# A change to a kernel

A Trainium2 kernel in raw Bass. Each change is traced through the code before it is run; then its result is given, and at the end why.

## The inputs

From the reference program:

~~~python
D_MODEL = 1024
BATCH = 1
SEQ = 256
DEPTH = 1
D_MIX = D_MODEL
ATTN_HEADS = 8
HEAD_DIM = 64
D_ATTN = ATTN_HEADS * HEAD_DIM
CONV_GROUPS = 8
D_CONV = D_MIX - D_ATTN
CONV_WIDTH = 3
IDX_HEADS = 8
IDX_DIM = 64
MAX_TOPK = 256
Q_BLOCK = 128
PEER_HEADS = 8
PEER_KEYS = 128
PEER_EXPERTS = PEER_KEYS * PEER_KEYS
PEER_HALF = 128
PEER_QDIM = 2 * PEER_HALF
PEER_TOPK = 16
EPS = 1e-6
SPLITS = [D_ATTN, D_ATTN, D_ATTN, D_CONV, D_CONV, D_CONV, IDX_HEADS * IDX_DIM, IDX_DIM, IDX_HEADS]
D_IN = sum(SPLITS)
DEPTH_2 = 2
N_Q_HEADS = 8
N_KV_HEADS = 2
ATTN_WIDTH = N_Q_HEADS * HEAD_DIM
KV_WIDTH = N_KV_HEADS * HEAD_DIM
WINDOW = 128
ATTN_BLOCK = 128
GMLP_GROUPS = 4
GMLP_GROUP_DIM = 128
GMLP_WIDTH = GMLP_GROUPS * GMLP_GROUP_DIM
CHUNK = 128
SPLITS_2 = (ATTN_WIDTH, KV_WIDTH, KV_WIDTH, ATTN_WIDTH,
          GMLP_WIDTH, GMLP_WIDTH, GMLP_WIDTH, D_MODEL, D_MODEL)
IN_WIDTH = sum(SPLITS_2)
ALPHA = (2 * DEPTH_2) ** 0.25
BETA = (8 * DEPTH_2) ** -0.25
LN_EPS = 1e-5
def setup_inputs(seed=0):
    out = dict(first_inputs(seed))
    for name, value in second_inputs(seed + 1).items():
        if name != "x":
            out[name + "_2"] = value
    return out
def setup_inputs(seed=0):
    import zlib
    import numpy as np
    out = dict(_drawn_inputs(seed))
    spreads = {}
    factors = {'norm2_w': 3.552,
     'q_norm_w': 8.0,
     'k_norm_w': 8.0,
     'conv_b': 8.0,
     'attn_out_norm_w': 4.049,
     'conv_out_norm_w': 4.512,
     'b_in_2': 8.0,
     'attn_sinks_2': 58.396,
     'gmlp_ln_g_2': 64.0,
     'gmlp_ln_b_2': 64.0,
     'b_spatial_2': 29.177,
     'b_out_2': 3.041}
    for name, (base, spread) in spreads.items():
        noise = np.random.default_rng([zlib.crc32(name.encode()), seed]).standard_normal(out[name].shape)
        drawn = base * np.exp(spread * noise) if base else spread * noise
        out[name] = __import__('jax').numpy.asarray(drawn.astype(out[name].dtype))
    for name, factor in factors.items():
        out[name] = (out[name] * factor).astype(out[name].dtype)
    return out
~~~

## The kernel

This version passes the check below. Parts that the changes do not touch are left out, as marked.

~~~python
from collections import namedtuple
from contextlib import ExitStack
import concourse.bass as bass
from concourse import mybir
ALU = mybir.AluOpType
ACT = mybir.ActivationFunctionType
AX = mybir.AxisListType.X
F32 = mybir.dt.float32
F32R = mybir.dt.float32r
I32 = mybir.dt.int32
U32 = mybir.dt.uint32
P = 128
# ... lines 13 to 15 left out
KC = D // P
# ... lines 17 to 33 left out
SLOTS, LOW_SLOTS = 14, 8
PAIRS = SLOTS - LOW_SLOTS
AHEAD = 2
EXPERTS = 4
N1W, N2W, B_ADA, CONV_W, CONV_B, ATT_W, CNV_W, Q_W, K_W, COLS = 0, 8, 16, 64, 76, 80, 84, 88, 89, 90
BQ, BK, BV, BUG, BZG, BZA, LCOLS = 0, 4, 5, 6, 10, 14, 18
GROUP_ROW = 512
def halves(name, n=512, chunks=KC, width=256):
    return [(name, at, min(width, n - at), chunks) for at in range(0, n, width)]
UNITS_1 = halves("iq") + [("idx", 0, 136, KC)]
for name in ("q", "k", "v", "cc", "cx", "cb"):
    UNITS_1 += halves(name)
UNITS_1 += halves("out", D)
MIX_UNITS = len(UNITS_1)
def queries_of(h):
    return ("wq", h * 2 * KEYS, 2 * KEYS, KC)
def keys_of(h):
    return ("sub", h * 2 * KEYS, 4 * KEYS, 1)
for h in range(0, EXPERT_HEADS, 2):
    UNITS_1 += [queries_of(h)] + ([queries_of(1)] if h == 0 else []) + [keys_of(h)] + ([queries_of(h + 1)] if h else [])
def columns_of(name, n):
    return [("columns", name, at, 0) for at in range(0, n, 2 * P)]
def rows_of(name, n, chunks):
    return [("rows", name, at, k) for at in range(0, n, 512) for k in range(0, chunks, 4)]
UNITS_2 = rows_of("vg", 512, KC) + columns_of("q", 512) + columns_of("kv", 2 * P) + columns_of("ug", 512) + columns_of("zg", 512) + \
    columns_of("za", 512) + rows_of("ga", D, KC) + rows_of("gg", D, KC) + rows_of("ba", D, HC) + rows_of("bg", D, HC) + rows_of("out", D, KC)
N1, N2 = len(UNITS_1), len(UNITS_2)
Piece = namedtuple("Piece", "unit column chunks place")
def pieces(units):
    out, place = [], 0
    for n, (name, at, width, chunks) in enumerate(units, BATCH):
        for j in range(width // P):
            out.append(Piece(n, j * P, chunks, place))
# ... lines 67 to 73 stand in the diff
assert len(LO_1) == len(PIECES_1)
def ada_column(n):
    return n if n >= 2 * KC else n // 2 + (KC if n % 2 == 0 else 0)
def raw_turn(n):
    return n - (n > OWN_UNIT)
def raw_unit(turn):
    return turn + (turn >= OWN_UNIT)
def starts(units):
    at = [0]
    for _, _, width, chunks in units:
        at.append(at[-1] + width * chunks)
    return at
AT_1 = starts(UNITS_1)
GROUP = 4
Use = namedtuple("Use", "name pieces tile owner")
def uses_of_layer():
    out, piece = [], 0
    def columns(name, n, owner="a"):
        nonlocal piece
        for _ in range(n):
            out.append(Use(name, (piece, piece + 1), None, owner))
            piece += 2
    def rows(name, n, chunks):
        nonlocal piece
        for _ in range(n):
            out.extend(Use(name, tuple(range(piece, piece + chunks // 2)), t, "d") for t in range(NT))
            piece += chunks // 2
    rows("vg", 1, KC)
    columns("q", 2)
    columns("kv", 1)
    columns("ug", 1)
    out.append(Use("vt", (), None, "a"))
    columns("ug", 1, "d")
# ... lines 107 to 158 left out
        self.eng, self.sem, self.n = eng, sem, 0
    def mark(self, ins):
        self.n += 1
        ins.then_inc(self.sem, 1)
    def wait(self, back=0):
        self.eng.wait_ge(self.sem, self.n - back)
    def link(self, ins):
        self.mark(ins)
        self.wait()
def build(nc, a, out):
    ctx = ExitStack()
    with ctx:
        def sb(name, shape, dt=F32):
            return ctx.enter_context(nc.sbuf_tensor(name, shape, dt))
        def sem(name):
            return ctx.enter_context(nc.semaphore(name))
        wring = sb("wring", [P, RING, WUNIT])
        with ExitStack() as rounded_parts:
            whi, wlo = [rounded_parts.enter_context(nc.sbuf_tensor(n, [P, PRING, WPIECE], F32R)) for n in ("whi", "wlo")]
            xh, xl, yh, yl = [rounded_parts.enter_context(nc.sbuf_tensor(n, [P, KC, T], F32R)) for n in ("xh", "xl", "yh", "yl")]
        low_pairs = sb("low_pairs", [P, LOW_SLOTS, 2 * D])
        SPARE_AT = 7936
        with ExitStack() as spare_stack:
            spare_stack.enter_context(nc.sbuf_tensor("to_spare", [P, SPARE_AT], F32))
            spare_parts = spare_stack.enter_context(nc.sbuf_tensor("spare_parts", [P, 4, WPIECE], F32R))
        rows = sb("rows", [P, PAIRS, 2 * D])
        xT = sb("xT", [P, KC, T])
        hT = sb("hT", [P, KC, T])
        work = sb("work", [P, 8192])
        wsT = sb("wsT", [P, LAYERS * 4, P])
        pq = sb("pq", [P, 2, 2, T])
        sink = sb("sink", [P, LAYERS, HEADS])
        cols = sb("cols", [P, COLS])
# ... lines 192 to 197 stand in the diff
        mean = sb("mean", [P, P])
        blk = sb("blk", [P, P])
        rstd = sb("rstd", [P, T])
        smax = sb("smax", [P, NT, HEADS])
        ssum = sb("ssum", [P, NT, HEADS])
        ssink = sb("ssink", [P, NT, HEADS])
        warm = sb("warm", [P, 1])
        ystat = sb("ystat", [P, NT, 2])
        top8 = sb("top8", [P, NT, 8])
        bn = sb("bn", [P, NT, 6])
        mv = sb("mv", [P, NT, 2])
        bn2 = sb("bn2", [P, NT, 2, 6])
        mv2 = sb("mv2", [P, NT, 2])
        flat = rows[:, :, :].rearrange("p r d -> p (r d)")
        class Area:
            def __init__(self, ap, at=0):
                self.ap, self.at = ap, at
            def take(self, n):
                self.at += n
                assert self.at <= self.ap.shape[1]
                return self.ap[:, self.at - n:self.at]
        r1 = Area(flat)
        ada = r1.take(ADA_RING * D).rearrange("p (s d) -> p s d", s=ADA_RING)
        p_buf = [r1.take(HEADS * P), r1.take(HEADS * T)]
        pt_buf = [r1.take(HEADS * P), r1.take(HEADS * T)]
        cbc = r1.take(D)
        y_place = Area(low_pairs[:, 6:, :].rearrange("p s d -> p (s d)"))
        sq = y_place.take(KC * T).rearrange("p (c t) -> p c t", t=T)
        cc = y_place.take(HC * T).rearrange("p (c t) -> p c t", t=T)
        ytok = y_place.take(NT * 512).rearrange("p (n f) -> p n f", n=NT)
        w1 = Area(work[:, :])
        iqT = w1.take(HC * T).rearrange("p (c t) -> p c t", t=T)
        ikT = w1.take(T)
# ... lines 231 to 257 left out
        expert = [w3.take(PICKS).bitcast(I32) for _ in range(EXPERTS)]
        negtop = w3.take(1)
        gate = [w3.take(PICKS) for _ in range(EXPERTS)]
        gate_sum = [w3.take(1) for _ in range(EXPERTS)]
        gate_inv = [w3.take(1) for _ in range(EXPERTS)]
        dots = [w3.take(PICKS) for _ in range(2)]
        act_dots = [w3.take(PICKS) for _ in range(2)]
        weight = [w3.take(PICKS) for _ in range(2)]
        assert w3.at <= 4096
        count16 = sb("count16", [P, PICKS], I32)
# ... lines 268 to 306 left out
        aux = ctx.enter_context(nc.psum_tensor("aux", [P, 6, 512], F32))
        peer_sum = [aux[:, 2 + 2 * t:4 + 2 * t, :].rearrange("p b n -> p (b n)") for t in range(NT)]
        h2_tok = [pj[:, :, :].rearrange("p b n -> p (b n)"), aux[:, 0:2, :].rearrange("p b n -> p (b n)")]
        x_loaded, c_loaded, cols_loaded, par_loaded = sem("x_loaded"), sem("c_loaded"), sem("cols_loaded"), sem("par_loaded")
        w_loaded, own_unit_loaded = [sem(f"w_loaded{s}") for s in range(RING)], sem("own_unit_loaded")
        ada_loaded = [sem(f"ada_loaded{s}") for s in range(ADA_RING)]
        ada_used = sem("ada_used")
        last_ada_loaded, last_ada_used = sem("last_ada_loaded"), sem("last_ada_used")
        pool_chain, dve_chain, act_chain = sem("pool_chain"), sem("dve_chain"), sem("act_chain")
        const_ready = sem("const_ready")
# ... lines 317 to 319 left out
        mod_ready = sem("mod_ready")
# ... lines 321 to 374 left out
        def chunk_out(m, width=T):
            b, j, _, _ = SEATS_1[m]
# ... lines 377 to 380 left out
        def done(units, token_major):
            n, out = 0, []
            for name, at, width, _ in units:
# ... lines 384 to 394 left out
        def bank_free(pe, m):
            b, j, first, _ = SEATS_1[m]
# ... lines 397 to 507 left out
        def _(sp):
            sp.dma_start(xT[:, :, :], a["xT"].rearrange("c p t -> p c t")).then_inc(x_loaded, 16)
            def load_ada(n):
                if n >= ADA_RING:
                    sp.wait_ge(ada_used, n - ADA_RING + 1)
# ... lines 513 to 571 left out
                        if l + 1 < LAYERS:
                            sp.wait_ge(x0_taken, 2 * NT)
                            sp.wait_ge(vn_ready, l * NT + NT)
                            load_rows(late_rows, "late_rows", l + 1, late_rows_loaded)
                    if unit - RING >= N1:
                        was, q = divmod(unit - RING - N1, N2)
                        wait_lo(sp, was, 2 * q)
                        wait_lo(sp, was, 2 * q + 1)
                    s = raw_turn(unit) % RING
                    sp.dma_start(wring[:, s, :], a["w2"][l, n]).then_inc(w_loaded[s], 16)
            for t in range(NT):
                for c in range(2):
                    sp.wait_ge(x_normed, (LAYERS - 1) * 2 * NT + 2 * t + c + 1)
                    sp.dma_start(out[tile_of(t), half(c)], res[:, t, half(c)]).then_inc(stored, 16)
            sp.wait_ge(stored, 16 * 2 * NT)
        @block.gpsimd
        def _(pool):
            chain = Chain(pool, pool_chain)
            pool.memset(eps[:, 0:1], RMS_EPS).then_inc(const_ready, 1)
            pool.memset(eps[:, 1:2], LN_EPS).then_inc(const_ready, 1)
            pool.memset(ones[:, :], 1.0).then_inc(const_ready, 1)
            pool.memset(mean[:, :], 1.0 / D).then_inc(const_ready, 1)
            chain.link(pool.memset(ident[:, :], 0.0))
            pool.affine_select(out=ident[:, :], in_=ident[:, :], compare_op=ALU.not_equal, fill=1.0, base=0,
                               pattern=[[-1, P]], channel_multiplier=1).then_inc(const_ready, 1)
            chain.link(pool.memset(blk[:, :], 1.0))
            pool.affine_select(out=blk[:, 0:DH], in_=blk[:, 0:DH], compare_op=ALU.is_ge, fill=0.0, base=DH - 1,
                               pattern=[[0, DH]], channel_multiplier=-1).then_inc(const_ready, 1)
            pool.affine_select(out=blk[:, DH:], in_=blk[:, DH:], compare_op=ALU.is_ge, fill=0.0, base=-DH,
                               pattern=[[0, DH]], channel_multiplier=1).then_inc(const_ready, 1)
            pool.iota(count16[:, :], pattern=[[1, PICKS]], base=0, channel_multiplier=0).then_inc(const_ready, 1)
            pool.memset(u[:, :, 0:2], 0.0).then_inc(const_ready, 1)
            for t in range(NT):
# ... lines 605 to 616 stand in the diff
            pool.affine_select(out=wsT[:, :, :], in_=wsT[:, :, :], compare_op=ALU.is_ge, fill=0.0, base=0,
                               pattern=[[0, LAYERS * 4], [1, P]], channel_multiplier=-1).then_inc(const_ready, 1)
            base = 4 + 2 + 4 + 4 + NT
            for c in range(HC):
                pool.wait_ge(taken_act, base + 4 + c + 1)
                pool.tensor_tensor(u[:, c, 2:], u[:, c, 2:], cc[:, c, :], ALU.mult).then_inc(u_ready, 1)
            for g in range(NT * EXPERT_HEADS):
                pool.wait_ge(routed, g + 1)
                for j in range(PICKS):
                    n = g * PICKS + j
                    if n == LAST_ADA_SLOT:
                        pool.wait_ge(last_ada_used, KC)
                    if n >= SLOTS:
                        pool.wait_ge(pair_used, n - SLOTS + 1)
                    pool.indirect_dma_start(
                        out=pair(n), out_offset=None, in_=a["peer_uv"],
                        in_offset=bass.IndirectOffsetOnAxis(ap=expert[g % EXPERTS][:, j:j + 1], axis=0)) \
                        .then_inc(pair_loaded[n % SLOTS], 16)
            pool.iota(distance, pattern=[[-1, T]], base=P, channel_multiplier=1).then_inc(bias_iota, 1)
            pool.wait_ge(bias_lin, HEADS)
            chain.link(pool.affine_select(out=bias8[:, :, :], in_=bias8[:, :, :], compare_op=ALU.is_ge, fill=MASKED,
                                          base=P, pattern=[[0, HEADS], [-1, T]], channel_multiplier=1))
            pool.affine_select(out=bias8[:, :, :], in_=bias8[:, :, :], compare_op=ALU.is_ge, fill=MASKED,
                               base=-1, pattern=[[0, HEADS], [1, T]], channel_multiplier=-1).then_inc(bias_ready, 1)
            for l in range(1, LAYERS):
                pool.wait_ge(late_rows_loaded, 16 * (l + 1))
                pool.wait_ge(x_normed, l * 2 * NT)
                for t in range(NT):
                    pool.wait_ge(x_turned, (l - 1) * 2 * NT + 2 * t + 2)
                    chain.link(pool.tensor_scalar(res[:, t, :], res[:, t, :], ALPHA, None, ALU.mult))
                    pool.tensor_tensor(res[:, t, :], res[:, t, :], out_row, ALU.add).then_inc(residual, 1)
        @block.scalar
        def _(act):
            chain = Chain(act, act_chain)
            act.dma_start(cbc, a["c"].partition_broadcast(P).rearrange("p o d -> p (o d)")).then_inc(c_loaded, 16)
# ... lines 652 to 659 stand in the diff
            act.wait_ge(sums, 1)
            nc.scalar.activation(rstd[:, :], aux[:, 0, 0:T], ACT.Sqrt, bias=eps[:, 0:1], scale=1.0 / D).then_inc(std_ready, 1)
            rounded = [0]
            def round_to(n):
                for k in range(rounded[0], n):
# ... lines 665 to 672 stand in the diff
            round_to(2)
            act.dma_start(wsT[:, :, :], a["wsT"].rearrange("g s t -> s g t")).then_inc(par_loaded, 16)
            act.dma_start(sink[:, :, :].rearrange("p l h -> p (l h)"),
                          a["sink"].partition_broadcast(P).rearrange("p o d -> p (o d)")).then_inc(par_loaded, 16)
            act.dma_start(lcol[:, :, :], a["lcol"]).then_inc(par_loaded, 16)
            taken = [0]
            def take(dst, width=T, sq_to=None):
                m = taken[0]
                taken[0] += 1
                chunk_wait(act, m)
                if sq_to is not None:
                    nc.scalar.activation(sq_to, chunk_out(m, width), ACT.Square).then_inc(qk_sq, 1)
                nc.scalar.copy(dst, chunk_out(m, width)).then_inc(taken_act, 1)
            for c in range(4):
                take(iqT[:, c, :])
            take(ikT)
            take(iw[:, :, :].rearrange("p n h -> p (n h)"), width=NT * HEADS)
            round_to(3)
            for b in range(6):
                act.wait_ge(idx_raw, b + 1)
                dst = relu[0][:, b * 512:(b + 1) * 512] if b < 2 else relu[1][:, (b - 2) * 512:(b - 1) * 512]
                nc.scalar.activation(dst, aux[:, b, :], ACT.Relu).then_inc(idx_relu, 1)
            round_to(4)
            for c in range(4):
                take(qn[:, c, :], sq_to=sq[:, c, :])
                if c % 2:
                    round_to(c + 5)
            for c in range(4):
                take(kn[:, c, :], sq_to=sq[:, 4 + c, :])
                if c % 2:
                    round_to(c + 9)
            def qk_root(n):
                for b in range(2):
                    act.wait_ge(qk_sum, 2 * n + b + 1)
                    nc.scalar.activation(sq[:, 4 * n + 2 * b:4 * n + 2 * b + 2, :].rearrange("p c t -> p (c t)"),
                                         aux[:, 2 * n + b, :], ACT.Sqrt, bias=eps[:, 0:1], scale=1.0 / DH).then_inc(qk_std, 1)
# ... lines 709 to 717 left out
            def exps(s, buf, t, l=None):
                act.wait_ge(s["negmax"], at(l, NT, t + 1))
                for h in range(HEADS):
                    nc.scalar.activation(probs(buf, t, h), probs(buf, t, h), ACT.Exp, bias=smax[:, t, h:h + 1],
# ... lines 722 to 745 left out
            for t in range(NT):
                act.wait_ge(att1["y_sq"], t + 1)
                nc.scalar.activation(ystat[:, t, 1:2], ystat[:, t, 0:1], ACT.Sqrt, bias=eps[:, 0:1], scale=1.0 / 512) \
                    .then_inc(att1["y_std"], 1)
            act.wait_ge(conv_sum, 1)
            nc.scalar.activation(rstd[:, :], aux[:, 4, 0:T], ACT.Sqrt, bias=eps[:, 0:1], scale=1.0 / 512).then_inc(conv_std, 1)
            for t in range(NT):
                ts = slice(t * P, (t + 1) * P)
                act.wait_ge(att1["y_turned"], t + 1)
                for c in range(HC):
                    nc.scalar.activation(yaT[:, c, ts], aux[:, 2 + t, c * P:(c + 1) * P], ACT.Copy,
                                         scale=cols[:, ATT_W + c:ATT_W + c + 1]).then_inc(att1["y_done"], 1)
# ... lines 758 to 772 left out
            for t, ts in enumerate(halves_):
                act.wait_ge(sums, 2 + t)
                nc.scalar.activation(rstd[:, ts], aux[:, 2 + t, 0:P], ACT.Sqrt, bias=eps[:, 0:1], scale=1.0 / D).then_inc(std_ready, 1)
            def shift(t):
                for c in range(KC):
                    act.wait_ge(h_scaled, (1 + t) * KC + c + 1)
                    h = hT[:, c, halves_[t]]
                    nc.scalar.activation(h, h, ACT.Identity, bias=mod[:, 3 * KC + c:3 * KC + c + 1]).then_inc(h_ready, 1)
# ... lines 781 to 799 left out
            def gate_exps(g):
                act.wait_ge(routed, g + 1)
                nc.scalar.activation(gate[g % EXPERTS], top, ACT.Exp, bias=negtop, accum_out=gate_sum[g % EXPERTS]).then_inc(gate_exp, 1)
# ... lines 803 to 811 left out
            for g in range(NT * EXPERT_HEADS):
                for k, (first, size) in enumerate(groups_of(g)):
# ... lines 814 to 817 left out
                    for j in range(first, first + size):
                        if g:
                            act.wait_ge(pair_used, (g - 1) * PICKS + j + 1)
                        nc.scalar.activation(diag[:, j, :], ident[:, :], ACT.Copy, scale=weight[g % 2][:, j:j + 1]).then_inc(diag_ready, 1)
# ... lines 822 to 838 left out
            for l in range(LAYERS):
                def col(n):
                    return lcol[:, l, n:n + 1]
                def take_pair(u, dst, func, bias):
                    wait_filled(act, l, u)
                    nc.scalar.activation(dst[0], bank(u)[:, 0:T], func, bias=col(bias[0]))
                    nc.scalar.activation(dst[1], bank(u)[:, T:], func, bias=col(bias[1])).then_inc(emptied["a"], 1)
                def take_columns(name, i, dst, func, bias):
                    take_pair(use(name, i), [dst[:, 2 * i + j, :] for j in range(2)], func, [bias + 2 * i + j for j in range(2)])
# ... lines 848 to 861 left out
                take_columns("q", 0, qT, ACT.Identity, BQ)
                layer_hi(act, l, 8, 9)
                take_columns("q", 1, qT, ACT.Identity, BQ)
                layer_hi(act, l, 10, 11)
                take_pair(use("kv"), [kT, vT], ACT.Identity, [BK, BV])
# ... lines 867 to 887 left out
                for t in range(NT):
                    act.wait_ge(vn_stat, l * NT + (t + 1))
                    nc.scalar.activation(mv[:, t, 1:2], mv[:, t, 1:2], ACT.Sqrt, bias=eps[:, 1:2]).then_inc(vn_std, 1)
# ... lines 891 to 917 left out
                for t in range(NT):
                    act.wait_ge(ln_stat, l * NT + t + 1)
                    nc.scalar.activation(mv2[:, t, 1:2], mv2[:, t, 1:2], ACT.Sqrt, bias=eps[:, 1:2]).then_inc(ln_std, 1)
# ... lines 921 to 927 left out
        def _(pe):
            mm = nc.tensor.matmul
# ... lines 930 to 937 left out
            def by_parts(o, w, x, start=True, stop=True):
                mm(o, w[0], x[0], start=start, stop=False)
                mm(o, w[0], x[1], start=False, stop=False)
                return mm(o, w[1], x[0], start=False, stop=stop)
            def input_parts(ready, count):
                seen = set()
                def chunk_parts(k):
                    if k not in seen:
                        pe.wait_ge(ready, count(k))
                        seen.add(k)
                    return xh[:, k, :], xl[:, k, :]
                return chunk_parts
            def whole(x, n, between=None, done=1):
                for _ in range(n):
                    hi, lo = parts(next_pieces(1))
                    chunks = hi.shape[1]
                    m = chunk[0]
                    chunk[0] += 1
                    bank_free(pe, m)
                    for k in range(chunks):
                        ins = by_parts(chunk_out(m), (hi[:, k, :], lo[:, k, :]), x(k), k == 0, k == chunks - 1)
                        if between:
                            between(k)
                    ins.then_inc(proj, done)
            def token_major(x):
                m = chunk[0]
                chunk[0] += NT
                for half_ in range(2):
                    w = part_pairs(next_pieces(2))
                    for t in range(NT):
                        if half_ == 0:
                            bank_free(pe, m + t)
                        o = chunk_out(m + t, 512)[:, half_ * 256:half_ * 256 + 256]
                        for k in range(KC):
                            ins = by_parts(o.rearrange("p (s n) -> p s n", s=2), [z[:, tile_of(t)] for z in x(k)], w(k),
                                           k == 0, k == KC - 1)
                        if half_ == 1:
                            ins.then_inc(proj, 1)
            def keep_busy(n, b):
                pe.wait_ge(const_ready, 12)
# ... lines 978 to 983 stand in the diff
            ins.then_inc(sums, 1)
            h_in = input_parts(h_split, lambda k: k + 1)
            def warm_up(n):
                for _ in range(n):
                    mm(aux[:, 1, 0:T], ident[:, :], xT[:, 0, :], start=True, stop=True)
            def first_products(k, n):
                pe.wait_ge(h_ready, k + 1)
                w_wait(pe, n)
                w, m = w_slot(n), 2 * n
                for j in range(1 if n == 2 else 2):
                    ins = mm(chunk_out(m + j), w[:, k, j * P:(j + 1) * P], hT[:, k, :], start=(k == 0 and j == 0), stop=(k == KC - 1),
                             skip_group_check=True)
                    if k == KC - 1 and n < 2:
                        ins.then_inc(proj, 1)
                if n == 2:
                    for t in range(NT):
                        ins = mm(chunk_out(m + 1)[:, t * HEADS:(t + 1) * HEADS], hT[:, k, tile_of(t)], w[:, k, P:P + HEADS], start=False, stop=(k == KC - 1),
# ... lines 1001 to 1013 stand in the diff
                for n in range(BATCH):
                    first_products(k, n)
            chunk[0] = BATCH_PIECES + 1
            whole(h_in, 1)
            pe.wait_ge(taken_act, 6)
            for t in range(NT):
                for h in range(HEADS):
                    r = slice(64 * (h // 4), 64 * (h // 4) + 64)
                    ins = mm(logit_bank(t, h), iqT[r, h % 4, t * P:(t + 1) * P], ikT[r, 0:(t + 1) * P], start=True, stop=True)
                    if h % (4 >> t) == (4 >> t) - 1:
                        ins.then_inc(idx_raw, 1)
            whole(h_in, 3)
            whole(h_in, 4)
            def qk_sums(n):
                pe.wait_ge(qk_sq, 4 * n + 4)
                pe.wait_ge(idx_relu, 2 + 2 * n)
                for b in range(2):
                    mm(aux[:, 2 * n + b, :], blk[:, :], sq[:, 4 * n + 2 * b:4 * n + 2 * b + 2, :].rearrange("p c t -> p (c t)"),
                       start=True, stop=True).then_inc(qk_sum, 1)
            qk_sums(0)
            token_major(h_in)
            qk_sums(1)
            whole(h_in, 4)
            def logits(s, q, k, l=None):
                for t in range(NT):
                    for h in range(HEADS):
                        ins = mm(logit_bank(t, h), q(h, t), k(h, (t + 1) * P), start=True, stop=True)
                        if h % (4 >> t) == (4 >> t) - 1:
                            ins.then_inc(s["logits"], 1)
            def turn_p(s, buf, l=None):
                for t in range(NT):
                    pe.wait_ge(s["probs"], at(l, NT * HEADS, (t + 1) * HEADS))
                    for k in range(t + 1):
                        for h in range(HEADS):
                            b = 2 * t + 2 * k + h // 4
                            ins = nc.tensor.transpose(aux[:, b, (h % 4) * P:(h % 4 + 1) * P], probs(buf, t, h)[:, k * P:(k + 1) * P], ident[:, :])
                            if h % 4 == 3:
                                ins.then_inc(s["p_turned"], 1)
            def sum_v(s, buf, v, l=None):
                for t in range(NT):
                    pe.wait_ge(s["p_out"], at(l, 6, 2 if t == 0 else 6))
                    for h in range(HEADS):
                        for k in range(t + 1):
                            ins = mm(aux[:, t, h * DH:(h + 1) * DH], probs_T(buf, t, k)[:, h, :], v(h, k), start=(k == 0), stop=(k == t))
                    ins.then_inc(s["summed"], 1)
            def turn_y(s, y, l=None):
                for t in range(NT):
                    pe.wait_ge(s["y_ready"], at(l, NT, t + 1))
                    for c in range(HC):
                        ins = nc.tensor.transpose(aux[:, 2 + t, c * P:(c + 1) * P], y[:, t, c * P:(c + 1) * P], ident[:, :])
# ... lines 1064 to 1072 left out
            for c in range(HC):
                pe.wait_ge(conv_sq, c + 1)
                ins = mm(aux[:, 4, 0:T], ones[:, :], sq[:, c, :], start=(c == 0), stop=(c == HC - 1))
# ... lines 1076 to 1079 left out
            for c in range(0, KC + 2, 2):
                if c < KC:
                    whole(mixed_in, 2)
                for k in range(max(c - 2, 0), c):
                    for t in range(NT):
                        pe.wait_ge(squares, KC + k + 1 if k < KC - 1 else 2 * KC + t)
                        ins = mm(aux[:, 2 + t, 0:P], ones[:, :], sq[:, k, t * P:(t + 1) * P], start=(k == 0), stop=(k == KC - 1))
                        if k == KC - 1:
                            ins.then_inc(sums, 1)
            def turn_h2(t):
                for c in range(KC):
                    ins = nc.tensor.transpose(h2_tok[t][:, c * P:(c + 1) * P], hT[:, c, t * P:(t + 1) * P], ident[:, :])
                ins.then_inc(h2_turned, 1)
            def score_query(h):
# ... lines 1094 to 1097 left out
                for s in range(2):
                    if h:
                        pe.wait_ge(queries_out, 2 * h + s - 1)
                    for k in range(KC):
                        ins = mm(aux[:, 4 + s, ts], w[:, k, s * P:(s + 1) * P], hT[:, k, ts], start=(k == 0), stop=(k == KC - 1))
                    ins.then_inc(queries, 1)
            def score_keys(h):
# ... lines 1105 to 1110 left out
                for t in range(1 if h == 0 else 0, NT):
                    for s in range(2):
                        ins = mm(aux[:, h % 2, (2 * t + s) * KEYS:(2 * t + s + 1) * KEYS], pq[:, h % 2, s, t * P:(t + 1) * P],
                                 w[:, 0, (2 * (h % 2) + s) * KEYS:(2 * (h % 2) + s + 1) * KEYS], start=True, stop=True)
                ins.then_inc(expert_scores, 1)
            def sum_pair(t, n):
                pe.wait_ge(diag_ready, n + 1)
                for c in range(KC):
                    ins = mm(peer_sum[t][:, c * P:(c + 1) * P], pair(n)[:, D + c * P:D + (c + 1) * P], diag[:, n % PICKS, :],
                             start=(n % (EXPERT_HEADS * PICKS) == 0 and c % 4 == 0), stop=False, skip_group_check=True)
                ins.then_inc(pair_used, 1)
            def early_scores_of_head_0():
                w_wait(pe, UNITS_1.index(queries_of(0)))
                w = w_slot(UNITS_1.index(queries_of(0)))
                for s in range(2):
                    for k in range(KC):
                        if s == 0:
                            pe.wait_ge(h_ready, KC + k + 1)
                        ins = mm(aux[:, 4 + s, 0:P], w[:, k, s * P:(s + 1) * P], hT[:, k, 0:P], start=(k == 0), stop=(k == KC - 1))
# ... lines 1130 to 1132 left out
                for s in range(2):
                    pe.wait_ge(early_query_out, s + 1)
                    ins = mm(aux[:, 0, s * KEYS:(s + 1) * KEYS], pq[:, 0, s, 0:P], w_slot(n)[:, 0, s * KEYS:(s + 1) * KEYS], start=True, stop=True)
# ... lines 1136 to 1140 left out
            def rows_pass(l, u, hi, lo, ready, at_=None, last_piece_behind=None):
                ts, last = tile_of(USES[u].tile), 2 * len(USES[u].pieces) - 1
                for i, p in enumerate(USES[u].pieces):
# ... lines 1144 to 1151 left out
                    for j in range(2):
# ... lines 1153 to 1155 left out
                        mm(bank(u), hi[:, k, ts], w_hi_[:, j, :], start=(k == 0), stop=False)
                        mm(bank(u), lo[:, k, ts], w_hi_[:, j, :], start=False, stop=False)
                        ins = mm(bank(u), hi[:, k, ts], w_lo_[:, j, :], start=False, stop=(k == last))
# ... lines 1159 to 1184 left out
            pe.wait_ge(const_ready, 12)
            for l in range(LAYERS):
# ... lines 1187 to 1206 left out
                def turn_quarter(src, t, c, b):
                    for q in range(4):
                        ins = nc.tensor.transpose(aux[:, b, q * P:(q + 1) * P], src[:, t, (4 * c + q) * P:(4 * c + q + 1) * P], ident[:, :])
# ... lines 1210 to 1224 left out
                if l == 0:
                    for t in range(NT):
                        for c in range(2):
                            for q in range(4):
                                ins = nc.tensor.transpose(aux[:, 2 * t + c, q * P:(q + 1) * P], xT[:, 4 * c + q, tile_of(t)], ident[:, :])
# ... lines 1230 to 1234 left out
                for t in range(NT):
                    ins = nc.tensor.transpose(bank(use("vt"))[:, tile_of(t)], vT[:, tile_of(t)], ident[:, :])
# ... lines 1237 to 1250 left out
                for t in range(NT):
                    pe.wait_ge(vn_ready, l * NT + (t + 1))
                    for g in range(4):
                        ins = mm(aux[:, 4 + t, g * P:(g + 1) * P], vg[:, t, g * P:(g + 1) * P], wsT[:, l * 4 + g, :], start=True, stop=True)
# ... lines 1255 to 1276 left out
        def _(dve):
            v = nc.vector
            chain = Chain(dve, dve_chain)
            def ada_dots(lo, hi):
                for n in range(lo, hi):
                    dve.wait_ge(ada_loaded[n % ADA_RING], 16 * (n // ADA_RING + 1))
                    tile = ada[:, n % ADA_RING, :]
                    v.tensor_tensor_reduce(tile, tile, cbc, 1.0, 0.0, ALU.mult, ALU.add,
                                           mod[:, ada_column(n):ada_column(n) + 1]).then_inc(ada_used, 1)
            def ada_bias(lo, hi):
                dve.wait_ge(ada_used, hi)
                chain.link(v.tensor_tensor(mod[:, lo:hi], mod[:, lo:hi], cols[:, B_ADA + lo:B_ADA + hi], ALU.add))
            def last_ada_tiles():
                dve.wait_ge(last_ada_loaded, 16)
                for c in range(KC):
                    tile = last_ada[:, c, :]
                    v.tensor_tensor_reduce(tile, tile, cbc, 1.0, 0.0, ALU.mult, ALU.add,
                                           mod[:, LAST_ADA + c:LAST_ADA + c + 1]).then_inc(last_ada_used, 1)
                dve.wait_ge(last_ada_used, KC)
                chain.link(v.tensor_tensor(mod[:, LAST_ADA:], mod[:, LAST_ADA:], cols[:, B_ADA + LAST_ADA:B_ADA + 6 * KC], ALU.add))
            def part(n):
                return mod[:, n * KC:(n + 1) * KC]
            def second_gain():
                chain.link(v.tensor_scalar(gain[:, :], part(4), 1.0, None, ALU.add))
                chain.link(v.tensor_tensor(gain[:, :], gain[:, :], cols[:, N2W:N2W + KC], ALU.mult))
            def second_norm():
                for t in range(NT):
                    ts = slice(t * P, (t + 1) * P)
                    dve.wait_ge(std_ready, 2 + t)
                    chain.link(v.reciprocal(rstd[:, ts], rstd[:, ts]))
                    for c in range(KC):
                        v.scalar_tensor_tensor(hT[:, c, ts], xT[:, c, ts], gain[:, c:c + 1], rstd[:, ts], ALU.mult, ALU.mult).then_inc(h_scaled, 1)
            dve.wait_ge(c_silu, 1)
            dve.wait_ge(cols_loaded, 16)
            lowered = [0]
            def low_to(n):
                for k in range(lowered[0], n):
                    split_lo(dve, "d", k)
                lowered[0] = n
            def h_low(c):
                dve.wait_ge(h_rounded, c + 1)
                v.tensor_tensor(xl[:, c, :], hT[:, c, :], full(xh[:, c, :]), ALU.subtract).then_inc(h_split, 1)
            dve.wait_ge(const_ready, 3)
            def first_dots(c):
                ada_dots(2 * c, 2 * c + 2)
            def scale_h(lo, hi):
                for c in range(lo, hi):
                    v.scalar_tensor_tensor(hT[:, c, :], xT[:, c, :], cols[:, N1W + c:N1W + c + 1], rstd[:, :], ALU.mult, ALU.mult).then_inc(h_scaled, 1)
            first_dots(0)
# ... lines 1326 to 1335 stand in the diff
            low_to(2)
            ada_dots(2 * KC, 2 * KC + ADA_RING)
            dve.wait_ge(taken_act, 6)
            dve.wait_ge(const_ready, 11)
            for h in range(HEADS):
                for t in range(NT):
                    dve.wait_ge(idx_relu, 2 * t + h // (4 >> t) + 1)
                    w, r = iw[:, t, head1(h):head1(h) + 1], probs(relu, t, h)
                    if h == 0:
                        chain.mark(v.tensor_scalar(score[t], r, w, None, ALU.mult))
                    else:
                        chain.wait(back=1)
                        chain.mark(v.scalar_tensor_tensor(score[t], r, w, score[t], ALU.mult, ALU.add))
            for t in range(NT):
                chain.wait(back=1)
                chain.mark(v.scalar_tensor_tensor(score[t], score[t], IDX_SCALE, keep[t], ALU.mult, ALU.add))
            for n in range(TOPK // 8):
                for t in range(NT):
                    chain.wait(back=1)
                    chain.mark(v.max(top8[:, t, :], score[t] if n == 0 else left[t]))
                for t in range(NT):
                    chain.wait(back=1)
                    chain.mark(v.match_replace(left[t], top8[:, t, :], score[t] if n == 0 else left[t], LOW))
            for t in range(NT):
                chain.wait(back=1)
                chain.mark(v.tensor_tensor(keep[t], score[t], left[t], ALU.is_gt))
            for t in range(NT):
                chain.wait(back=1 - t)
                v.tensor_scalar(keep[t], keep[t], 1.0, -MASKED, ALU.subtract, ALU.mult).then_inc(keep_ready, 1)
            for n, (z, w) in enumerate(((qn, Q_W), (kn, K_W))):
                dve.wait_ge(qk_std, 2 * n + 2)
                r = sq[:, 4 * n:4 * n + 4, :].rearrange("p c t -> p (c t)")
                z = z.rearrange("p c t -> p (c t)")
                chain.link(v.reciprocal(r, r))
                v.scalar_tensor_tensor(z, z, cols[:, w:w + 1], r, ALU.mult, ALU.mult).then_inc(qk_ready, 1)
            def mask_logits(s, buf, bias, t, l=None):
                for h in range(HEADS):
                    dve.wait_ge(s["logits"], at(l, 6, 2 * t + h // (4 >> t) + 1))
                    chain.mark(v.tensor_tensor_reduce(probs(buf, t, h), logit_bank(t, h), bias(t, h), ATT_SCALE, LOW,
                                                      ALU.add, ALU.max, smax[:, t, h:h + 1]))
# ... lines 1376 to 1391 left out
            for c in range(HC):
                dve.wait_ge(u_ready, c + 1)
                chain.mark(v.tensor_scalar(cc[:, c, :], u[:, c, 2:T + 2], cols[:, CONV_W + 2 * HC + c:CONV_W + 2 * HC + c + 1],
                                           cols[:, CONV_B + c:CONV_B + c + 1], ALU.mult, ALU.add))
            for tap in (1, 0):
                for c in range(HC):
                    chain.wait(back=HC - 1)
                    chain.mark(v.scalar_tensor_tensor(cc[:, c, :], u[:, c, tap:T + tap], cols[:, CONV_W + tap * HC + c:CONV_W + tap * HC + c + 1],
                                                      cc[:, c, :], ALU.mult, ALU.add))
# ... lines 1401 to 1406 left out
            for t in range(NT):
                dve.wait_ge(att1["probs"], (t + 1) * HEADS)
                chain.link(over_sums(att1, ytok, t))
                v.tensor_tensor_reduce(p_buf[t][:, 0:512], ytok[:, t, :], ytok[:, t, :], 1.0, 0.0, ALU.mult, ALU.add,
# ... lines 1411 to 1419 left out
            for c in range(HC):
                v.scalar_tensor_tensor(cc[:, c, :], cc[:, c, :], cols[:, CNV_W + c:CNV_W + c + 1], rstd[:, :], ALU.mult, ALU.mult) \
# ... lines 1422 to 1431 left out
            for c in range(KC):
# ... lines 1433 to 1436 left out
                if c < KC - 1:
                    v.scalar_tensor_tensor(xT[:, c, :], chunk_out(m), mod[:, 2 * KC + c:2 * KC + c + 1], xT[:, c, :], ALU.mult, ALU.add) \
# ... lines 1439 to 1445 left out
                else:
                    for t in range(NT):
                        ts = slice(t * P, (t + 1) * P)
                        v.scalar_tensor_tensor(xT[:, c, ts], chunk_out(m)[:, ts], mod[:, 2 * KC + c:2 * KC + c + 1], xT[:, c, ts], ALU.mult, ALU.add) \
# ... lines 1450 to 1475 left out
            def route_pairs(g):
                chain.link(v.tensor_tensor(combo.rearrange("p (k n) -> p k n", n=PICKS),
                                           half_top[:, 0, :].unsqueeze(2).broadcast_to([P, PICKS, PICKS]),
                                           half_top[:, 1, :].unsqueeze(1).broadcast_to([P, PICKS, PICKS]), ALU.add))
# ... lines 1480 to 1483 left out
            def route_experts(g):
# ... lines 1485 to 1490 left out
                chain.link(v.tensor_reduce(flat2(picked), rows_, AX, ALU.add))
                if g >= EXPERTS:
                    dve.wait_ge(pair_used, (g - EXPERTS + 1) * PICKS)
                v.scalar_tensor_tensor(expert[g % EXPERTS], picked[:, 0, :], float(KEYS), picked[:, 1, :], ALU.mult, ALU.add).then_inc(routed, 1)
# ... lines 1495 to 1498 left out
            def dot(g, j):
# ... lines 1500 to 1502 left out
                v.tensor_tensor_reduce(row, row, h2_tok[g // EXPERT_HEADS], 1.0, 0.0, ALU.mult, ALU.add,
# ... lines 1504 to 1513 left out
            def join(t):
                for c in range(KC):
                    x = xT[:, c, t * P:(t + 1) * P]
                    v.scalar_tensor_tensor(x, peer_sum[t][:, c * P:(c + 1) * P], mod[:, 5 * KC + c:5 * KC + c + 1], x, ALU.mult, ALU.add) \
# ... lines 1518 to 1558 left out
            for l in range(LAYERS):
                def vg_add(t):
                    wait_filled(dve, l, use("vg", t))
                    dve.wait_ge(vg_rows_loaded, 16)
                    v.tensor_tensor(vg[:, t, :], bank(use("vg", t)), vg_rows[:, l, :], ALU.add).then_inc(emptied["d"], 1)
                def gate_add(name, c, t):
# ... lines 1565 to 1567 left out
                    v.tensor_tensor(z[:, t, half(c)], bank(u), row[:, half(c)], ALU.add).then_inc(emptied["d"], 1)
# ... lines 1569 to 1574 left out
                def merge(c, t):
                    branch("bg", c, t)
                    wait_emptied(dve, l, use("bg", 2 * c + t))
                    v.tensor_tensor(sga[:, t, half(c)], sga[:, t, half(c)], sgg[:, t, half(c)], ALU.add).then_inc(gated, 1)
# ... lines 1579 to 1581 left out
                def add_out(c, t):
# ... lines 1583 to 1589 left out
                    v.tensor_tensor(z, bank(u), z, ALU.add).then_inc(emptied["d"], 1)
                    wait_emptied(dve, l, u)
                    chain.mark(v.bn_stats(bn2[:, t, c, :], z))
                def layer_norm(t):
# ... lines 1594 to 1598 left out
                    for c in range(2):
# ... lines 1600 to 1602 left out
                        v.scalar_tensor_tensor(z, z, mv2[:, t, 1:2], norm_rows[:, D + c * 512:D + (c + 1) * 512], ALU.mult, ALU.add).then_inc(x_normed, 1)
# ... lines 1604 to 1619 left out
                if l == 0:
                    dve.wait_ge(late_rows_loaded, 16)
                    for t in range(NT):
                        for c in range(2):
                            dve.wait_ge(x0_turned, 2 * t + c + 1)
                            v.scalar_tensor_tensor(res[:, t, half(c)], aux[:, 2 * t + c, :], ALPHA, out_row[:, half(c)], ALU.mult, ALU.add) \
# ... lines 1626 to 1628 left out
                for t in range(NT):
# ... lines 1630 to 1634 left out
                    v.tensor_tensor(ssink[:, t, :], smax[:, t, :], sk, ALU.add).then_inc(att2["sink_in"], 1)
# ... lines 1636 to 1638 left out
                for j in range(2):
                    ins = v.tensor_scalar(ug[:, 2 + j, :], bank(use("ug", 1))[:, j * T:(j + 1) * T], lcol[:, l, BUG + 2 + j:BUG + 3 + j], None, ALU.add)
# ... lines 1641 to 1643 left out
                for t in range(NT):
# ... lines 1645 to 1648 left out
                    v.scalar_tensor_tensor(z, z, mv[:, t, 1:2], lnv_b, ALU.mult, ALU.add).then_inc(vn_ready, 1)
                for t in range(NT):
                    dve.wait_ge(att2["sink_exp"], l * NT + (t + 1))
                    chain.link(v.tensor_tensor(ssum[:, t, :], ssum[:, t, :], ssink[:, t, :], ALU.add))
# ... lines 1653 to 1666 left out
                for t in range(NT):
                    dve.wait_ge(mixed, l * NT + (t + 1))
                    chain.mark(v.tensor_tensor(zg[:, :, tile_of(t)], by_chunk(aux[:, 4 + t, :]), by_chunk(brow[:, l, :]), ALU.add))
# ... lines 1670 to 1716 left out
def kernel(**inputs):
# ... lines 1718 to 1746 left out
    arrays = {
# ... lines 1748 to 1755 left out
        "cols": np.concatenate([col(x["norm1_w"]), col(x["norm2_w"]), col(x["b_ada"]), col(x["conv_w"].reshape(-1)), col(x["conv_b"]),
# ... lines 1757 to 1779 left out
~~~

## The check

Each version is built for the chip and then run in the instruction-level simulator with its race detector on. The run must end, and the outputs must be finite and agree with the reference within bounds. A version can fail by a data race, a semaphore race, a deadlock, NaN or inf, wrong values, a read of memory that it has not written, or a refusal by the build. The simulator fills memory that was never written with NaN and refuses most reads of bytes that still belong to an earlier tile.

## Change 1, to the kernel above

~~~diff
--- before.py
+++ after.py
@@ -67,7 +67,7 @@
             place += 1
     return out
 BATCH, BATCH_PIECES, OWN_UNIT = 3, 5, 4
-WARM = (5, 2, 2)
+WARM = (12, 5, 2, 2)
 ADA_AFTER = {4: range(16, 21), 7: (21, 22), 8: (23, 24), 9: (25, ), 16: range(26, 29), 18: range(29, 40)}
 PIECES_1 = pieces(UNITS_1[BATCH:MIX_UNITS])
 LO_1 = "d" * 2 + "p" * 14 + "d" * 16
@@ -192,6 +192,7 @@
         lcol = sb("lcol", [P, LAYERS, LCOLS])
         mod = sb("mod", [P, 48])
         gain = sb("gain", [P, KC])
+        scale_bias = sb("scale_bias", [P, KC])
         eps = sb("eps", [P, 2])
         ident = sb("ident", [P, P])
         ones = sb("ones", [P, P])
@@ -605,12 +606,6 @@
                 chain.link(pool.memset(keep[t], 0.0))
                 pool.affine_select(out=keep[t], in_=keep[t], compare_op=ALU.is_ge, fill=LOW, base=t * P,
                                    pattern=[[-1, (t + 1) * P]], channel_multiplier=1).then_inc(const_ready, 1)
-            pool.wait_ge(cols_loaded, 16)
-            for c in range(KC):
-                pool.wait_ge(ada_used, 2 * c + 2)
-                pool.tensor_scalar(gain[:, c:c + 1], mod[:, KC + c:KC + c + 1], cols[:, B_ADA + KC + c:B_ADA + KC + c + 1], 1.0,
-                                   ALU.add, ALU.add).then_inc(mod_ready, 1)
-                pool.tensor_tensor(mod[:, c:c + 1], mod[:, c:c + 1], cols[:, B_ADA + c:B_ADA + c + 1], ALU.add).then_inc(mod_ready, 1)
             for n in range(2, LO_1.rindex("p") + 1):
                 split_lo(pool, "p", n)
             pool.wait_ge(par_loaded, 48)
@@ -652,8 +647,10 @@
             act.dma_start(cols[:, :], a["cols"]).then_inc(cols_loaded, 16)
             act.wait_ge(c_loaded, 16)
             nc.scalar.activation(cbc, cbc, ACT.Silu).then_inc(c_silu, 1)
-            act.wait_ge(const_ready, 2)
+            act.wait_ge(const_ready, 3)
+            nc.scalar.activation(scale_bias[:, :], cols[:, B_ADA + KC:B_ADA + 2 * KC], ACT.Identity, bias=ones[:, 0:1]).then_inc(mod_ready, 1)
             nc.scalar.activation(warm[:, :], eps[:, 0:1], ACT.Sqrt)
+            act.wait_ge(mod_ready, 1)
             act.wait_ge(x_loaded, 16)
             for c in range(KC):
                 nc.scalar.activation(sq[:, c, :], xT[:, c, :], ACT.Square).then_inc(squares, 1)
@@ -665,8 +662,11 @@
                     split_hi(act, k)
                 rounded[0] = n
             for c in range(KC):
+                act.wait_ge(ada_used, 2 * c + 2)
+                nc.scalar.activation(gain[:, c:c + 1], mod[:, KC + c:KC + c + 1], ACT.Identity, bias=scale_bias[:, c:c + 1]).then_inc(mod_ready, 1)
+                nc.scalar.activation(mod[:, c:c + 1], mod[:, c:c + 1], ACT.Identity, bias=cols[:, B_ADA + c:B_ADA + c + 1]).then_inc(mod_ready, 1)
                 act.wait_ge(h_scaled, c + 1)
-                act.wait_ge(mod_ready, 2 * c + 2)
+                act.wait_ge(mod_ready, 2 * c + 3)
                 nc.scalar.activation(hT[:, c, :], hT[:, c, :], ACT.Identity, bias=mod[:, c:c + 1], scale=gain[:, c:c + 1]).then_inc(h_ready, 1)
                 act.wait_ge(h_ready, c + 1)
                 nc.scalar.copy(xh[:, c, :], hT[:, c, :]).then_inc(h_rounded, 1)
@@ -978,6 +978,8 @@
                 for _ in range(n):
                     mm(aux[:, b, 0:2 * P], ident[:, :], wsT[:, 0:2, :].rearrange("p g t -> p (g t)"), start=True, stop=True)
             pe.wait_ge(const_ready, 7)
+            for _ in range(WARM[0]):
+                mm(aux[:, 1, 0:P], ident[:, :], blk[:, :], start=True, stop=True)
             for c in range(KC):
                 pe.wait_ge(squares, c + 1)
                 ins = mm(aux[:, 0, 0:T], ones[:, :], sq[:, c, :], start=(c == 0), stop=(c == KC - 1))
@@ -1001,13 +1003,13 @@
                                  skip_group_check=True)
                     if k == KC - 1:
                         ins.then_inc(proj, 2)
-            warm_up(WARM[0])
+            warm_up(WARM[1])
             first_products(0, 0)
             first_products(0, 1)
-            warm_up(WARM[1])
+            warm_up(WARM[2])
             first_products(1, 0)
             first_products(1, 1)
-            warm_up(WARM[2])
+            warm_up(WARM[3])
             first_products(0, 2)
             first_products(1, 2)
             for k in range(2, KC):
@@ -1326,10 +1328,12 @@
             dve.wait_ge(std_ready, 1)
             chain.link(v.reciprocal(rstd[:, :], rstd[:, :]))
             dve.wait_ge(x_loaded, 16)
-            scale_h(0, 4)
+            scale_h(0, 2)
             first_dots(1)
-            scale_h(4, KC)
-            for c in range(2, KC):
+            scale_h(2, 5)
+            first_dots(2)
+            scale_h(5, KC)
+            for c in range(3, KC):
                 first_dots(c)
             for c in range(KC):
                 h_low(c)
~~~

### Trace

1. Hunks, in order.
 - WARM grows from three entries to four: (12, 5, 2, 2).
 - A new SBUF tensor `scale_bias` [P, KC] is added, with KC = 8: 32 bytes per partition.
 - Pool loses its `cols_loaded` wait, its eight `ada_used` waits and its 16 increments of `mod_ready`, with the writes of `gain` and mod columns 0..7.
 - ScalarE waits for `const_ready` 3 instead of 2, writes `scale_bias` from `cols` columns B_ADA+8..B_ADA+15 with bias `ones[:, 0:1]`, increments `mod_ready`, and after the warm Sqrt waits for `mod_ready` 1.
 - The ScalarE loop over c gains an `ada_used` wait and the two writes of `gain` and `mod`; its `mod_ready` wait becomes 2c+3.
 - TensorE gains 12 matmuls into `aux` bank 1, columns 0..127.
 - The `warm_up` calls use indices 1, 2, 3.
 - VectorE splits `scale_h` as 0..2, 2..5, 5..8, with `first_dots(1)` and `first_dots(2)` between.

2. Warm-up matmuls. Operands are `ident` and `blk`, behind `pe.wait_ge(const_ready, 7)`. Pool's increments are eps column 0 (1), eps column 1 (2), ones (3), mean (4), ident (5), and the two halves of blk (6, 7). Both operands are finished at 7. The output is [128, 128] fp32, 512 bytes in one bank, with SBUF inputs and a PSUM output, so it is legal. Does anyone else touch bank 1 then? The next writer is `warm_up`, also bank 1 and on the same engine, where the Trainium skill says matmuls start and complete in program order. ScalarE's first printed read of that bank, the Relu on `aux[:, b, :]`, waits for `idx_raw`, which comes much later. The square sums use bank 0. This closes.

3. WARM indexing. The three printed calls use 1, 2, 3 and the new loop uses 0, giving 5, 2, 2 as before for the old calls. All indices are within four entries.

4. VectorE order. `first_dots(0)` does n = 0, 1 and `ada_used` becomes 2. Then comes the `std_ready` wait, which needs ScalarE's Sqrt of `aux[:, 0, 0:T]`; that precedes ScalarE's loop, so nothing waits in a circle. `scale_h(0, 2)` brings `h_scaled` to 2, `first_dots(1)` brings `ada_used` to 4, `scale_h(2, 5)` gives 5, `first_dots(2)` gives 6, `scale_h(5, 8)` gives 8, and `first_dots(3)` to (7) end at 16. All eight chunks are still scaled and all 16 tiles still dotted exactly once. The dots wait only for `ada_loaded`, and the loader waits for `ada_used` at n-ADA_RING+1, in rising order. No cycle appears.

5. ScalarE loop, c = 0: it waits for `ada_used` 2. By `ada_column`, n = 0 goes to column 8 and n = 1 to column 0, so KC+0 and 0 are both written. At c = 3 it waits for 8; n = 6 and 7 write columns 11 and 3. At c = 7 it waits for 16; n = 14 and 15 write columns 15 and 7. The values agree with the old formula: gain = mod[8+c] + (b_ada[8+c] + 1), shift = mod[c] + b_ada[c].

6. Count of `mod_ready`. The scale_bias write gives 1, and each trip gives 2, so after trip c it is 1 + 2(c+1) = 2c+3. At c = 0 that is 3, at c = 3 it is 9, at c = 7 it is 17. The wait covers both writes of the trip before the hT activation takes them as bias and scale. All printed increments are now on ScalarE. Any other waiter on `mod_ready` would be in left-out lines; none is printed.

7. In the loop, is `scale_bias` visible to its reader? `act.wait_ge(mod_ready, 1)` stands before the squares, so the read as a [P, 1] bias is ordered after its write. This matters because the Trainium skill's VectorE page reports stale same-engine reads without a semaphore, and the same for a ScalarE accumulator output used as the next scale. Closed.

8. In the loop, `cols[:, B_ADA + c:...]` is read as bias. Who orders the load of `cols` before it? `ada_used` is incremented by VectorE after `dve.wait_ge(cols_loaded, 16)`, which stands before any dot. Waiting for `ada_used` 2 therefore carries the completed load over to ScalarE. Closed for the loop.

9. The early read is different. ScalarE's sequence, with no line left out between, is:
 - `act.dma_start(cbc, ...).then_inc(c_loaded, 16)`
 - `act.dma_start(cols[:, :], a["cols"]).then_inc(cols_loaded, 16)`
 - `act.wait_ge(c_loaded, 16)`
 - the Silu, incrementing `c_silu`
 - `act.wait_ge(const_ready, 3)`
 - `nc.scalar.activation(scale_bias[:, :], cols[:, B_ADA + KC:B_ADA + 2 * KC], ...)`.
 
 The read covers columns 24..31 of `cols`. Does any of these waits imply `cols_loaded` 16? `c_loaded` counts the first DMA, into `cbc`, and the second was issued after it. The Trainium skill's DMA page says completion is not FIFO per issuing engine, and only the full 16 means that a DMA's data landed.

10. Could `const_ready` 3 bring the order by another road? Its first three increments are Pool memsets of `eps` and `ones`, at the start of Pool's stream, before any wait on `cols_loaded` (the old one stood after the keep masks, and is now gone). `c_silu` is ScalarE's own. So no semaphore path leads from the `cols` DMA's completion to this read. The DMA write and the activation read of the same SBUF bytes are unordered on every schedule.

11. What could the read return? Where the DMA has not landed, the bytes are unwritten, NaN in the simulator. The Silu and its table load delay the read, so by timing the data may have landed. The missing order does not depend on that timing.

12. The bias `ones[:, 0:1]` is finished at `const_ready` 3, and `eps[:, 0:1]` for the Sqrt at 1. The removed Pool waits: the printed Pool instructions that follow read neither `cols` nor `mod`. `gain` is rewritten by `second_gain` on VectorE; VectorE's `h_low(7)` waits for `h_rounded` 8, which comes after all ScalarE uses of `gain`, and `second_gain` is a second-norm step whose call site is left out.

13. Weighing: counts, loops, PSUM use and values hold. One fault remains and is certain in the ordering graph: the activation into `scale_bias` reads `cols` with no wait for `cols_loaded`. With the race detector on, the forecast is a data race between the DMA into `cols` and that activation. A read of unwritten bytes is the lesser alternative, if the load is late.

Verdict before the run: it fails with a data race (chance of passing: 4 in 100).

### Result

The version failed with a data race.

~~~text
RaceCondition: Single-core race (core 0)
READ(cols) without proper synchronization with prior op WRITE(cols) that updates cols_loaded to 16, but this READ only waited on cols_loaded >= 0. The prior op is SDMA packets on HWDGE queue of Activation (qActDynamicHW) engines 0,1,2,3,4,5,6,7,8,9,10,11,12,13,14,15 (#1 on engine 0).
Prior Instruction I-1484 : ACT DMACopy out=[dt.float32@cols_set:[[90, 128], [1, 90]]] in=[dt.float32@in_cols_set:[[90, 128], [1, 90]]] queue=qActDynamicHW mode=Copy oob_is_err=True cce_op=AluOpType.bypass single_packet=False ant_dge_precooked=True  update:S[cols_loaded]+=16
Current Instruction I-1488 : ACT Activation wait:S[const_ready]>=3 out=[dt.float32@scale_bias_set:[[8, 128], [1, 8]]] in=[dt.float32@cols_set+24:[[90, 128], [1, 8]], dt.float32@ones_set:[[128, 128], [1, 1]], 1, 0] func=ActivationFunctionType.Identity  update:S[mod_ready]++1
~~~

## Trying a fix

Step 9 found this fault. The message's write, I-1484, is the Activation-queue DMA into `cols` that brings `cols_loaded` to 16; its read, I-1488, is the activation into `scale_bias` at offset 24, which waits only for `const_ready` 3. A wait for `cols_loaded` 16 on ScalarE before that read is needed.

~~~diff
--- before.py
+++ after.py
@@ -649,4 +649,5 @@
             nc.scalar.activation(cbc, cbc, ACT.Silu).then_inc(c_silu, 1)
             act.wait_ge(const_ready, 3)
+            act.wait_ge(cols_loaded, 16)
             nc.scalar.activation(scale_bias[:, :], cols[:, B_ADA + KC:B_ADA + 2 * KC], ACT.Identity, bias=ones[:, 0:1]).then_inc(mod_ready, 1)
             nc.scalar.activation(warm[:, :], eps[:, 0:1], ACT.Sqrt)
~~~

The added wait names the full 16 of the DMA into `cols`, so that write is ordered before the read. The DMA is issued earlier in ScalarE's own stream and waits for nothing later, so no deadlock arises. No count or space changes. The remaining risk is a second race that the first one hid, for instance over `gain`, `mod` or a reader of `mod_ready` in left-out lines; the printed orderings make that a small one. Chance of passing: 90 in 100.

The patched version passed the check.

The patched version passed, so with the full count of `cols_loaded` awaited on ScalarE the reported race is gone and no other fault showed; it was not run on a chip. The patch cures the fault and keeps every part of the change. ScalarE now holds its warm Sqrt and squares behind the `cols` load, an overlap given up. The wait could equally stand just before `act.wait_ge(const_ready, 3)`.

## Why change 1 failed

The deciding rule is from the Trainium skill's DMA page: only the full 16 means that a DMA's data landed, and completion is not FIFO per issuing engine. That ScalarE issued the load earlier in its own stream does not order its later activation after the load's write.

Before the change Pool formed `gain` after `pool.wait_ge(cols_loaded, 16)`; the change removed that wait with the block.

A chip is exposed too: a late load gives wrong bytes in `scale_bias`, then in `gain` and `hT`. How often that would happen is not run.

The trace in hindsight. The forecast was right. Steps 9 and 10 decided it: they name the exact pair and rule out `c_loaded`, `const_ready` and `c_silu` as carriers. The patched version settles the open doubt of step 6 for the simulator: no unseen waiter on `mod_ready` broke the new count. It also bears out steps 2 and 4 there. It does not test step 8: with the patch ScalarE waits for `cols_loaded` 16 itself before the loop, so step 8 rests on the printed `dve.wait_ge(cols_loaded, 16)` before the dots. Steps 6 and 12 rested partly on left-out lines and said so. The alternative of a read of unwritten bytes did not show in the run.

To carry over. When work moves to another engine, list the waits of the removed block and check that each new read of a DMA-loaded tensor is ordered after the full count of that DMA's own semaphore, even when the reading engine issued the DMA itself.
